# A change to a kernel

A Trainium2 kernel in raw Bass. Each change is traced through the code before it is run; then its result is given, and at the end why.

## The inputs

From the reference program:

~~~python
D_MODEL = 1024
BATCH = 1
SEQ = 128
DEPTH = 1
DEC_BATCH = 1
DEC_SEQ = 1024
PAST_LEN = 256
GRID_W = 64
N_RET_HEADS = 8
RET_DK = 64
RET_DV = 128
D_RET_QK = N_RET_HEADS * RET_DK
D_RET_V = N_RET_HEADS * RET_DV
RET_CHUNK = 128
D_CONV = 1024
CONV_W = 3
N_EXPERTS = 16
EC_CAPACITY_FACTOR = 2
EXPERT_FF = 1024
RMS_EPS = 1e-6
GN_EPS = 1e-5
ROPE_BASE = 10000.0
SPLIT_POINTS = (
    D_RET_QK,
    2 * D_RET_QK,
    2 * D_RET_QK + D_RET_V,
    2 * D_RET_QK + 2 * D_RET_V,
    2 * D_RET_QK + 2 * D_RET_V + D_CONV,
    2 * D_RET_QK + 2 * D_RET_V + 2 * D_CONV,
    2 * D_RET_QK + 2 * D_RET_V + 3 * D_CONV,
    2 * D_RET_QK + 2 * D_RET_V + 3 * D_CONV + D_MODEL,
)
D_IN_TOTAL = 2 * D_RET_QK + 2 * D_RET_V + 3 * D_CONV + 2 * D_MODEL
kernel_name = 'hybrid_retention_shortconv_ecmoe_diffusion_step'
_drawn_inputs = setup_inputs
def setup_inputs(seed: int = 0) -> dict:
    key = jax.random.key(seed)
    ks = jax.random.split(key, 26)
    f32 = jnp.float32
    def nrm(k, shape, scale):
        return jax.random.normal(k, shape, f32) * scale
    base_logit = jnp.asarray(np.log(2.0 ** (5 + np.arange(N_RET_HEADS)) - 1.0), f32)
    st_shape = (DEC_BATCH, DEPTH, N_RET_HEADS, RET_DK, RET_DV)
    return {
        'x_prompt': nrm(ks[0], (BATCH, SEQ, D_MODEL), 1.0),
        'x_sample': nrm(ks[1], (DEC_BATCH, DEC_SEQ, D_MODEL), 1.0),
        'state_ret_fwd': nrm(ks[2], st_shape, 1.0),
        'state_ret_bwd': nrm(ks[3], st_shape, 1.0),
        'c': nrm(ks[4], (DEC_BATCH, D_MODEL), 1.0),
        'c_ctx': nrm(ks[5], (D_MODEL,), 1.0),
        'w_ada': nrm(ks[6], (DEPTH, D_MODEL, 6 * D_MODEL), 0.5 * D_MODEL ** -0.5),
        'b_ada': nrm(ks[7], (DEPTH, 6 * D_MODEL), 0.02),
        'norm_pre_mix': 1.0 + nrm(ks[8], (DEPTH, D_MODEL), 0.05),
        'norm_post_mix': 1.0 + nrm(ks[9], (DEPTH, D_MODEL), 0.05),
        'norm_pre_ffn': 1.0 + nrm(ks[10], (DEPTH, D_MODEL), 0.05),
        'norm_post_ffn': 1.0 + nrm(ks[11], (DEPTH, D_MODEL), 0.05),
        'w_in': nrm(ks[12], (DEPTH, D_MODEL, D_IN_TOTAL), D_MODEL ** -0.5),
        'ret_decay_fwd': base_logit + nrm(ks[13], (DEPTH, N_RET_HEADS), 0.05),
        'ret_decay_bwd': base_logit + nrm(ks[14], (DEPTH, N_RET_HEADS), 0.05),
        'ret_norm_g': 1.0 + nrm(ks[15], (DEPTH, D_RET_V), 0.05),
        'conv_w': nrm(ks[16], (DEPTH, CONV_W, D_CONV), CONV_W ** -0.5),
        'w_ret_o': nrm(ks[17], (DEPTH, D_RET_V, D_MODEL), D_RET_V ** -0.5),
        'w_conv_o': nrm(ks[18], (DEPTH, D_CONV, D_MODEL), D_CONV ** -0.5),
        'w_o': nrm(ks[19], (DEPTH, D_MODEL, D_MODEL), D_MODEL ** -0.5),
        'w_router': nrm(ks[20], (DEPTH, D_MODEL, N_EXPERTS), D_MODEL ** -0.5),
        'w_gate': nrm(ks[21], (DEPTH, N_EXPERTS, D_MODEL, EXPERT_FF), D_MODEL ** -0.5),
        'w_up': nrm(ks[22], (DEPTH, N_EXPERTS, D_MODEL, EXPERT_FF), D_MODEL ** -0.5),
        'w_down': nrm(ks[23], (DEPTH, N_EXPERTS, EXPERT_FF, D_MODEL), EXPERT_FF ** -0.5),
    }
def setup_inputs(seed=0):
    import zlib
    import numpy as np
    out = dict(_drawn_inputs(seed))
    spreads = {}
    factors = {'norm_post_ffn': 4.006, 'ret_norm_g': 3.835}
    for name, (base, spread) in spreads.items():
        noise = np.random.default_rng([zlib.crc32(name.encode()), seed]).standard_normal(out[name].shape)
        drawn = base * np.exp(spread * noise) if base else spread * noise
        out[name] = __import__('jax').numpy.asarray(drawn.astype(out[name].dtype))
    for name, factor in factors.items():
        out[name] = (out[name] * factor).astype(out[name].dtype)
    return out
~~~

## The kernel

This version passes the check below. Parts that the changes do not touch are left out, as marked.

~~~python
from contextlib import ExitStack, contextmanager
import concourse.bass as bass
from concourse import mybir
import numpy as np
ALU = mybir.AluOpType
ACT = mybir.ActivationFunctionType
F32 = mybir.dt.float32
F32R = mybir.dt.float32r
U32 = mybir.dt.uint32
AX_X = mybir.AxisListType.X
P = 128
D = 1024
KD = D // P
CTX, LAT = 128, 1024
TOK = CTX + LAT
NT = TOK // P
HEADS, DK, DV = 8, 64, 128
PAIRS = HEADS // 2
GRID_W = 64
NB = 3
CB = TOK // NB
# ... lines 22 to 27 stand in the diff
RMS_EPS, GN_EPS = 1e-6, 1e-5
COL_G, COL_CB, COL_CC, COL_CX, COL_GA, COL_GB = 16, 24, 32, 40, 48, 56
HEAD_Q, HEAD_K, HEAD_V = 0, HEADS * DK, 2 * HEADS * DK
# ... lines 31 to 44 left out
GROUP_BANK = [2, 3, 4, 5, 2]
# ... lines 46 to 52 left out
def shape_tables():
    i = np.arange(P)
    f = np.float32
    ident = np.eye(P, dtype=f)
    diff = (i[None, :] - i[:, None]).astype(f)
# ... lines 58 to 63 stand in the diff
    c = np.arange(DK)
    where = np.where((c < 32)[None, :], (t // GRID_W)[:, None], (t % GRID_W)[:, None]).astype(f)
    ang = where * inv[c % 16][None, :]
    cos, sin = np.cos(ang).astype(f), np.sin(ang).astype(f)
# ... lines 68 to 74 stand in the diff
def parts_of(b):
    return [(0, slice(0, CTX)), (1, slice(CTX, CB))] if b == 0 else [(1, slice(b * CB, (b + 1) * CB))]
def each(eng, count, body):
    body(0)
    with eng.Fori(1, count) as i:
        body(i)
class Steps:
    def __init__(self, eng, sem):
        self.eng, self.sem, self.base, self.n = eng, sem, 0, 0
    def did(self, ins):
        ins.then_inc(self.sem, 1)
        self.n += 1
# ... lines 87 to 89 left out
    def loop(self, count, per, start=0):
        with self.eng.Fori(start, count) as i:
            before = self.n
            self.base, self.n = before + (i - start) * per, 0
            yield i
            assert self.n == per, (self.n, per)
        self.base, self.n = 0, before + (count - start) * per
    def each(self, count, per, body):
        before = self.n
        body(0)
        assert self.n - before == per, (self.n - before, per)
        with self.loop(count, per, start=1) as i:
            body(i)
    def settle_but_last(self):
        self.eng.wait_ge(self.sem, self.base + self.n - 1)
def build(nc, x_prompt, x_sample, state_f, state_b, c, c_ctx, w_ada, b_ada, n_pre_mix, n_post_mix,
          n_pre_ffn, n_post_ffn, w_in, dec_f, dec_b, gn_g, conv_w, w_ret_o, w_conv_o, w_o, w_router,
          w_gate, w_up, w_down, small_tab, rope_tab, y_prompt, y_sample, new_f, new_b):
    with ExitStack() as ctx:
        BASE = 16512
        def at(name, offset, shape, dt=F32):
            return nc.alloc_sbuf_tensor_at(name, shape, dt, offset=BASE + offset)
        def sem(name):
            return ctx.enter_context(nc.semaphore(name))
        def dram(name, shape):
            return nc.dram_tensor(name, shape, F32, kind="Internal").ap()
        FT = TOK * 4
        SL = D * 4
        A_H = 0
        A_W = 2 * KD * FT
        A_ZA = A_W + 6 * SL
        A_ZB = A_ZA + KD * FT
        A_C = A_ZB + KD * FT
# ... lines 123 to 133 left out
        off = A_C
# ... lines 135 to 143 left out
        ident = small[:, 0:P]
# ... lines 145 to 154 left out
        lg = const("lg", [P, 3, HEADS])
        lgt = const("lgt", [P, 5, 3, HEADS])
# ... lines 157 to 162 stand in the diff
        x_ms, x_rstd = stats[:, 32:32 + NT], stats[:, 48:48 + NT]
        f_ms, f_rs = x_ms, x_rstd
# ... lines 165 to 168 left out
        A_S = off
# ... lines 170 to 201 left out
        Z = A_ZA
# ... lines 203 to 209 left out
        x1 = [at(f"x1_{j}", Z + (14 + j) * SL, [P, D]) for j in range(2)]
        h2 = [at(f"h2_{j}", Z + (16 + j) * SL, [P, D]) for j in range(2)]
        h2T = at("h2T", A_S, [P, KD, P])
# ... lines 213 to 245 stand in the diff
            return aff[:, bass.ds(n, 1), 0:1, :].rearrange("p a b e -> p (a b e)")
        ps = ctx.enter_context(nc.psum_tensor("ps", [P, 8, 512], F32))
        mod_d = dram("mod_d", [2, 4 * D])
        merged_d = dram("merged_d", [KD, P, TOK])
# ... lines 250 to 256 stand in the diff
        ys = y_sample[0].rearrange("(t p) d -> t p d", p=P)
        def cols(w, j):
            return w[:, bass.ds(j * P, P)].rearrange("(k p) n -> p k n", p=P)
# ... lines 260 to 270 left out
        norm_ffn_in, g2_ready = sem("norm_ffn_in"), sem("g2_ready")
# ... lines 272 to 278 left out
        turned, t_evicted, scored, sm_ready = sem("turned"), sem("t_evicted"), sem("scored"), sem("sm_ready")
# ... lines 280 to 294 left out
        x1_ready, x1_sq, h2_ready = sem("x1_ready"), sem("x1_sq"), sem("h2_ready")
        x1_stored, h2_stored = ([sem(f"{n}{j}") for j in range(2)] for n in ("x1_stored", "h2_stored"))
        h2_turned, h2T_ready, logit_made, logit_max, logit_exp, aff_done = (
            sem(n) for n in ("h2_turned", "h2T_ready", "logit_made", "logit_max", "logit_exp", "aff_done"))
        aff_turned, affT_ready, sel_ready, sel_turned, sel_read = (
# ... lines 300 to 310 stand in the diff
        f_sq, f_rstd, f_scaled = sem("f_sq"), sem("f_rstd"), sem("f_scaled")
        y_ready, y_stored = sem("y_ready"), sem("y_stored")
# ... lines 313 to 322 left out
        def _(sp):
            for j, v in enumerate((c_ctx, c[0])):
                sp.dma_start(c_in[j * KD:(j + 1) * KD, :], v.rearrange("(r p) -> r p", p=P)).then_inc(c_landed, 16)
            sp.dma_start(small[:], small_tab[:, 0:N_SMALL]).then_inc(small_in, 16)
# ... lines 327 to 336 left out
            def load_w(i, t0, per, c_, src):
                sp.wait_ge(w_lo_done, t0 + per * i + c_ - 1)
                sp.dma_start(w_raw[:, c_ % 2], src).then_inc(w_in_s[c_ % 2], 16)
            w = w_in[0]
            sp.dma_start(rope[:], rope_tab).then_inc(rope_in, 16)
            def load_pair(i):
                for c_ in range(PANEL_UNITS):
# ... lines 344 to 346 left out
                    rows = w[2 * c_ * P:(2 * c_ + 2) * P, :].rearrange("(k p) n -> p k n", p=P)
# ... lines 348 to 396 left out
            def load_tab(j, w_):
                sp.dma_start(tabs[:, 2 * j + w_, :], mod_d[w_:w_ + 1, j * D:(j + 1) * D].broadcast_to([P, D])).then_inc(tabs_in[w_], 16)
            def load_norm(j, v):
                sp.dma_start(norm_bc[:, j, :], v[0:1, :].broadcast_to([P, D])).then_inc(tabs_in[0], 16)
# ... lines 401 to 411 left out
            def load_m(t, b, src):
                sp.wait_ge(m_lo_done, t - 1)
# ... lines 414 to 453 stand in the diff
                sp.dma_start(f_all[:, 3 * g:3 * g + 3, :], ffn_d[3 * g * P:(3 * g + 3) * P, :].rearrange("(t p) d -> p t d", p=P))\
                  .then_inc(f_in_s[g], 16)
            for t in range(NT):
                sp.wait_ge(y_ready, t + 1)
                sp.dma_start(ys[t - 1] if t else yp, y_all[:, t, :]).then_inc(y_stored, 16)
            sp.wait_ge(y_stored, 16 * NT)
        @block.gpsimd
        def _(pool):
# ... lines 462 to 495 left out
            def store_share(n):
# ... lines 497 to 499 left out
                pool.dma_start(merged_d[bass.ds(n, 1)].rearrange("a p t -> (a p) t"), merged[:]).then_inc(merged_stored, 16)
                pool.wait_ge(mod_row_ready, n + 1)
                plain(pool)
                pool.dma_start(mod_d[:, bass.ds(512 * n, 512)].rearrange("(a w) n -> a w n", a=1), mod_row[:]).then_inc(mod_row_stored, 16)
# ... lines 504 to 512 left out
            def store(t, b):
                pool.wait_ge(m_sq, t + 1)
                rstd(stats[:, 8 + b:9 + b], stats[:, 4 + b:5 + b], rms_eps[:, 0:1]).then_inc(m_rstd, 1)
                pool.wait_ge(x1_ready, t + 1)
                plain(pool)
                pool.dma_start(x1_d[bass.ds(t, 1)].rearrange("a p d -> (a p) d"), x1[b][:]).then_inc(x1_stored[b], 16)
                pool.wait_ge(x1_sq, t + 1)
                rstd(stats[:, 12 + b:13 + b], stats[:, 6 + b:7 + b], rms_eps[:, 0:1]).then_inc(x1_rstd, 1)
                pool.wait_ge(h2_ready, t + 1)
                plain(pool)
                pool.dma_start(h2_d[bass.ds(t * P, P), :], h2[b][:]).then_inc(h2_stored[b], 16)
            with pool_steps.loop(4, 4) as i:
                store(2 * i, 0)
                store(2 * i + 1, 1)
# ... lines 527 to 548 stand in the diff
                    gather(e + 1)
                pool.wait_ge(out_ready, 2 * e + 2)
                if e:
                    pool.wait_ge(added_l, 16 * e)
# ... lines 553 to 559 stand in the diff
                ts, t = slice(3 * g, 3 * g + 3), 3 * g + 2
                pool.wait_ge(f_in_s[g], 16)
                pool.tensor_tensor(y_all[:, t, :], f_all[:, t, :], g2[:, 1, :], ALU.mult).then_inc(f_scaled, 1)
                pool.wait_ge(f_sq, 3 * g + 3)
                rstd(f_rs[:, ts], f_ms[:, ts], rms_eps[:, ts]).then_inc(f_rstd, 1)
            pool.wait_ge(state_stored, 32 * PAIRS)
        @block.tensor
        def _(pe):
            def bank(b, n):
# ... lines 569 to 571 left out
            pe.transpose(bank(6, 2 * KD), c_in[:], ident[0:2 * KD, 0:2 * KD]).then_inc(front_turned, 1)
            def modulation(j):
# ... lines 574 to 576 left out
                for k in range(KD):
                    mm = pe.matmul(ps[0:2, j, :], cond[:, k, :], ada[j % 2][:, k, :], start=(k == 0), stop=(k == KD - 1))
                mm.then_inc(ada_done, 1)
            def turn_x(t):
# ... lines 581 to 583 left out
                for k in range(KD):
                    tr = pe.transpose(ps[:, 4 + 2 * (t % 2) + k // 4, (k % 4) * P:(k % 4 + 1) * P], xa[:, t, k * P:(k + 1) * P], ident)
                tr.then_inc(x_turned, 1)
# ... lines 587 to 593 left out
            for j in range(2 * KD):
                tr = pe.transpose(ps[:, 0, 2 * j:2 * j + 2], mrow[:, j // 4, (j % 4) * P:(j % 4 + 1) * P], ident[0:2, 0:2])
# ... lines 596 to 598 left out
            def project(t, slot, hi, lo, made=None):
                pe.wait_ge(w_lo_done, t + 1)
                for b in range(NB):
                    for k in range(KD):
# ... lines 603 to 608 left out
                        mm = pe.matmul(out, w_lo[:, slot, k, :], xh, start=False, stop=(k == KD - 1))
                mm.then_inc(projected, 1)
            def panel_tile(i, t, first):
# ... lines 612 to 620 left out
                for k in range(KD):
# ... lines 622 to 628 left out
                    mm = pe.matmul(out, h_lo[:, k, ts], p_hi[:, k, :], start=False, stop=(k == KD - 1))
# ... lines 630 to 753 left out
            def mix(n, b, half, first=False):
# ... lines 755 to 761 left out
                for k in range(KD):
# ... lines 763 to 767 left out
                    wh, wl = wo_hi[:, k, half * 512:half * 512 + 512], wo_lo[:, k, half * 512:half * 512 + 512]
                    pe.matmul(out, m_hi[b][:, k, :], wh, start=(k == 0), stop=False)
                    pe.matmul(out, m_hi[b][:, k, :], wl, start=False, stop=False)
                    mm = pe.matmul(out, m_lo[b][:, k, :], wh, start=False, stop=(k == KD - 1))
                if half:
                    mm.then_inc(m_made, 1)
            def turn_h2(n, b):
                pe.wait_ge(h2_ready, n + 1)
                pe.wait_ge(h2T_ready, n)
                for k in range(KD):
                    tr = pe.transpose(ps[:, 4 + k // 4, (k % 4) * P:(k % 4 + 1) * P], h2[b][:, k * P:(k + 1) * P], ident)
                tr.then_inc(h2_turned, 1)
            def route(n):
                pe.wait_ge(h2T_ready, n + 1)
                pe.wait_ge(logit_exp, n)
                for k in range(KD):
                    mm = pe.matmul(ps[:, 6, 0:EXPERTS], h2T[:, k, :], w_rt[:, k, :], start=(k == 0), stop=(k == KD - 1))
                mm.then_inc(logit_made, 1)
# ... lines 786 to 808 left out
            pe.transpose(ps[0:EXPERTS, 1, 0:P], aff[:, 0, 0, :], ident).then_inc(aff_turned, 1)
            pe.wait_ge(sel_ready, 2)
            id16, id48 = ident[0:EXPERTS, 0:EXPERTS], ident[0:E2 + EXPERTS, 0:E2 + EXPERTS]
            pe.transpose(ps[:, 4, 0:48], sel_v[:, 0:CAP_L], id48)
            pe.transpose(ps[:, 4, 48:96], sel_f[:, 0:CAP_L], id48)
            pe.transpose(ps[0:CAP_C, 4, 96:112], sel_v[0:EXPERTS, CAP_L:CAP], id16)
# ... lines 815 to 866 stand in the diff
            expert(EXPERTS - 1, True)
        @block.scalar
        def _(act):
            steps = Steps(act, act_step)
# ... lines 871 to 876 left out
            act.activation(cond[:], ps[:, 6, 0:2 * KD].rearrange("p (w k) -> p k w", w=2), ACT.Silu).then_inc(front_act, 1)
# ... lines 878 to 880 left out
            def square_x(t):
                act.wait_ge(ss_done, t)
                plain(act)
                act.activation(sq[:], xa[:, bass.ds(t, 1), :].rearrange("p a n -> p (a n)"), ACT.Square, scale=D ** -0.5,
                               accum_out=x_ms[:, bass.ds(t, 1)]).then_inc(ss_done, 1)
# ... lines 886 to 933 left out
            for b in range(NB):
# ... lines 935 to 938 left out
                with act.Fori(0, KD) as k:
                    for w_, at_ in parts_of(b):
                        ins = act.activation(h_hi[:, bass.ds(k, 1), at_], xF[:, bass.ds(k, 1), at_], ACT.Identity,
# ... lines 942 to 1037 left out
            def high_of_first(b):
                act.wait_ge(m_in[b], 16)
                ins = act.copy(m_hi[b][:, 0:KD - 1, :], m_raw[b][:, 0:KD - 1, :])
# ... lines 1041 to 1065 left out
            def square_x1(n, b):
                act.wait_ge(x1_ready, n + 1)
                act.wait_ge(m_sq, n + 1)
                act.activation(sq2[:], x1[b][:], ACT.Square, scale=D ** -0.5, accum_out=stats[:, 6 + b:7 + b]).then_inc(x1_sq, 1)
            def h2_features(n):
                act.wait_ge(h2_turned, n + 1)
                if not isinstance(n, int) or n:
                    act.wait_ge(logit_made, n)
                act.copy(h2T[:].rearrange("p (a k) n -> p a (k n)", a=2), ps[:, 4:6, :]).then_inc(h2T_ready, 1)
# ... lines 1075 to 1096 left out
                mix_step(2 * i + 4, 0, 16 * (i + 3))
            mix_step(7, 1, 16 * 5)
            mix_step(8, 0)
# ... lines 1100 to 1125 stand in the diff
                act.wait_ge(f_in_s[t // 3], 16)
                if t:
                    act.wait_ge(f_sq, t)
                act.activation(sq3[:], f_all[:, t, :], ACT.Square, scale=D ** -0.5, accum_out=f_ms[:, t:t + 1]).then_inc(f_sq, 1)
        @block.vector
        def _(dve):
            steps = Steps(dve, dve_step)
# ... lines 1133 to 1157 left out
            dve.scalar_tensor_tensor(lg[:], acc, -2.0, lg[:], ALU.mult, ALU.add).then_inc(front_dve, 1)
# ... lines 1159 to 1187 left out
            def split_panel(i, c_):
                dve.wait_ge(w_hi_done, UNITS * i + c_ + 1)
                ks = slice(2 * c_, 2 * c_ + 2)
# ... lines 1191 to 1511 left out
            def tables(w_):
                dve.wait_ge(tabs_in[w_], 16 * (3 if w_ else 5))
# ... lines 1514 to 1539 left out
            mix_step(7, 1, 1, 16 * 4)
            mix_step(8, 0, 1, 16 * 4, more=False)
# ... lines 1542 to 1547 stand in the diff
            dve.wait_ge(affT_ready, 1)
            for rows, pool_of, first, rounds in ((slice(0, EXPERTS), affT[0:EXPERTS, HALF:HALF + CTX], CAP_L, CAP_C // 8),
                                                 (slice(0, E2 + EXPERTS), affT[:, 0:HALF], 0, CAP_L // 8)):
                for r in range(rounds):
# ... lines 1552 to 1556 left out
                    settle()
                    did(dve.match_replace(pool_of, sel_v[rows, here], pool_of, -1.0))
# ... lines 1559 to 1568 stand in the diff
            dve.wait_ge(sel_flipped, 1)
            dve.tensor_tensor(val_l[:], a_v, b_v, ALU.max).then_inc(sel_read, 1)
            did(dve.tensor_tensor(spare, a_v, b_v, ALU.is_ge))
            did(dve.scalar_tensor_tensor(d, a_i, -float(HALF), b_i, ALU.add, ALU.subtract))
            settle()
# ... lines 1574 to 1601 stand in the diff
                    did(dve.tensor_tensor(y_all[:, t, :], f_all[:, t, :], g2[:, min(t, 1), :], ALU.mult))
                settle()
                dve.wait_ge(f_rstd, g + 1)
# ... lines 1605 to 1611 stand in the diff
        "conv_w", "w_ret_o", "w_conv_o", "w_o", "w_router", "w_gate", "w_up", "w_down"]
_OUTS = [(1, CTX, D), (1, LAT, D), (1, 1, HEADS, DK, DV), (1, 1, HEADS, DK, DV)]
# ... lines 1614 to 1631 left out
~~~

## The check

Each version is built for the chip and then run in the instruction-level simulator with its race detector on. The run must end, and the outputs must be finite and agree with the reference within bounds. A version can fail by a data race, a semaphore race, a deadlock, NaN or inf, wrong values, a read of memory that it has not written, or a refusal by the build. The simulator fills memory that was never written with NaN and refuses most reads of bytes that still belong to an earlier tile.

## Change 1, to the kernel above

~~~diff
--- before.py
+++ after.py
@@ -22,6 +22,7 @@
 EXPERTS = 16
 CAP_L, CAP_C = 2 * LAT // EXPERTS, 2 * CTX // EXPERTS
 CAP = CAP_L + CAP_C
+CAP_Q = D // 4
 HALF = LAT // 2
 HALF_T = HALF // P
 E2 = 2 * EXPERTS
@@ -58,6 +59,9 @@
     fwd, bwd = np.maximum(diff, 0), np.maximum(-diff, 0)
     scale = f(DK ** -0.5)
     mfwd, mbwd = (diff >= 0).astype(f) * scale, (diff <= 0).astype(f) * scale
+    spread = np.zeros((P, P), f)
+    spread[i % 32, i] = i % 32 < CAP_C
+    offset = np.where(i % 32 < CAP_C, i // 32, 4 * TOK + i).astype(f)[:, None]
     pos = np.stack([P - 1 - i, i, np.full(P, P), i + 1, P - i, np.ones(P)], 1).astype(f)
     inv = (f(10000.0) ** (-np.arange(16, dtype=f) / f(16))).astype(f)
     t = np.arange(LAT)
@@ -68,7 +72,7 @@
     sin = np.where((c % 32 < 16)[None, :], -sin, sin)
     rope = np.stack([cos, sin], 1).reshape(LAT // P, P, 2, DK).transpose(1, 0, 2, 3)
     small = np.concatenate([ident, fwd, bwd, mfwd, mbwd, pos, np.full((P, NT), -0.5, f), np.full((P, 4), GN_EPS, f),
-                            np.full((P, NT), RMS_EPS, f), ident[::-1]], 1)
+                            np.full((P, NT), RMS_EPS, f), ident[::-1], spread, offset], 1)
     return small.astype(f), rope.astype(f)
 N_POS = 6
 N_SMALL = 5 * P + N_POS + NT + 4 + NT
@@ -157,6 +161,7 @@
         zeta = const("zeta", [P, HEADS, 2])
         xi = const("xi", [P, HEADS, 2])
         gchunk = const("gchunk", [P, HEADS])
+        A_DECAY = off
         decay = const("decay", [P, HEADS, P])
         s0 = const("s0", [P, HEADS, P])
         stats = const("stats", [P, 64])
@@ -213,33 +218,45 @@
         sq2 = at("sq2", A_S + SL, [P, D])
         w_rt = at("w_rt", A_S + 2 * SL, [P, KD, EXPERTS])
         aff = at("aff", A_S + 2 * SL + 512, [P, 1 + HALF_T, 3, EXPERTS])
-        flip = at("flip", A_S + SL, [P, P])
+        flip = at("flip", A_S + SL, [P, 2 * P + 1])
         affT = at("affT", A_S + 3 * SL, [E2 + EXPERTS, HALF + CTX])
         sel_v = at("sel_v", A_S + 3 * SL + FT, [E2 + EXPERTS, CAP])
         sel_i = at("sel_i", A_S + 3 * SL + FT + 576, [E2 + EXPERTS, CAP], U32)
         sel_f = at("sel_f", A_S + 3 * SL + FT + 1152, [E2 + EXPERTS, CAP])
         A_V = A_S + 2 * SL + 1472
         val_l = at("val_l", A_V, [P, EXPERTS])
-        val_c = at("val_c", A_V + 64, [CAP_C, EXPERTS])
+        val_c = at("val_c", A_V + 64, [P, EXPERTS])
         idx_l = at("idx_l", A_V + 128, [P, EXPERTS], U32)
         idx_c = at("idx_c", A_V + 192, [CAP_C, EXPERTS], U32)
         halves = at("halves", A_V + 256, [P, 2, E2 + EXPERTS])
-        wq = [at(f"wq{j}", j * 2 * SL, [P, KD, 2 * P]) for j in range(12)]
-        xg_l = at("xg_l", Z, [P, D])
-        xg_c = at("xg_c", Z + SL, [CAP_C, D])
-        xT = at("xT", Z + 2 * SL, [P, KD, CAP])
-        sg = at("sg", Z + 2 * SL + 4608, [P, 2, CAP])
-        hid = at("hid", Z + 3 * SL + 4608, [P, KD, CAP])
-        outT = at("outT", Z + 3 * SL + 2 * 4608, [P, KD, CAP])
-        ot_l = at("ot_l", Z + 3 * SL + 3 * 4608, [P, D])
-        ot_c = at("ot_c", Z + 4 * SL + 3 * 4608, [CAP_C, D])
+        row_c = at("row_c", A_V + 640, [P, EXPERTS], U32)
+        sel_c = at("sel_c", A_V + 704, [CAP_C, 2 * EXPERTS])
+        assert A_V + 832 <= A_S + 2 * SL + 2304
+        raw = [at(f"raw{j}", j * 2 * SL, [P, 2, D]) for j in range(12)]
+        e_hi = [at(f"e_hi{j}", Z + j * 2 * SL, [P, 2, D], F32R) for j in range(4)]
+        e_lo = [at(f"e_lo{j}", Z + (8 + 2 * j) * SL, [P, 2, D], F32R) for j in range(4)]
+        xg_l = at("xg_l", Z + 16 * SL, [P, D])
+        xg_c = at("xg_c", Z + 17 * SL, [CAP_C, D])
+        x_hi = at("x_hi", A_DECAY, [P, KD, P], F32R)
+        x_lo = at("x_lo", A_DECAY + SL, [P, KD, P], F32R)
+        hid = at("hid", A_S, [P, D])
+        hT_hi = at("hT_hi", A_S + SL, [P, KD, P], F32R)
+        sg_c = at("sg_c", A_S + 2 * SL, [P, CAP_Q])
+        xc = at("xc", A_S + 2 * SL + 2304, [P, KD, 32])
+        hT_lo = at("hT_lo", A_S + 3 * SL, [P, KD, P], F32R)
+        ot_l = at("ot_l", A_S + 4 * SL, [P, D])
+        hid_c = at("hid_c", A_S + 5 * SL, [P, CAP_Q])
+        hcT = at("hcT", A_S + 5 * SL + 1024, [P, 2, P])
+        ot_c = at("ot_c", A_S + 5 * SL + 2048, [P, CAP_Q])
         zero = at("zero", A_S, [P, D])
-        g2 = at("g2", Z + 9 * SL, [P, 2, D])
-        norm_ffn = at("norm_ffn", Z + 17 * SL, [P, D])
+        assert BASE + A_S + 5 * SL + 3072 <= nc.sbuf_usable_end
+        x1_lat = at("x1_lat", 16 * SL, [P, NT - 1, D])
+        x1_ctx = at("x1_ctx", 0, [P, D])
+        g2 = at("g2", SL, [P, 2, D])
+        norm_ffn = at("norm_ffn", 3 * SL, [P, D])
+        y_all = at("y_all", 4 * SL, [P, NT, D])
+        f_all = at("f_all", Z, [P, NT, D])
         sq3 = at("sq3", Z + 16 * SL, [P, D])
-        x1_all = at("x1_all", 0, [P, NT, D])
-        f_all = at("f_all", 10 * SL, [P, NT, D])
-        y_all = at("y_all", Z, [P, NT, D])
         def aff_of(n):
             if isinstance(n, int) and n > HALF_T:
                 return aff[:, n - HALF_T, 2, :]
@@ -250,7 +267,8 @@
         z_d = dram("z_d", [HEADS, P, TOK])
         x1_d = dram("x1_d", [NT, P, D])
         h2_d = dram("h2_d", [TOK, D])
-        ffn_d = dram("ffn_d", [TOK, D])
+        ffn_d = dram("ffn_d", [TOK + P // 4, D])
+        ffn_q = ffn_d.rearrange("t (a n) -> (t a) n", a=4)
         xp = x_prompt[0]
         xs = x_sample[0].rearrange("(t p) d -> t p d", p=P)
         yp = y_prompt[0]
@@ -300,11 +318,14 @@
             sem(n) for n in ("aff_turned", "affT_ready", "sel_ready", "sel_turned", "sel_read"))
         flip_in, sel_copied, sel_flipped = sem("flip_in"), sem("sel_copied"), sem("sel_flipped")
         zero_ready, ffn_zeroed = sem("zero_ready"), sem("ffn_zeroed")
-        wq_in = [sem(f"wq_in{j}") for j in range(12)]
-        unit_made, unit_act, unit_dve = sem("unit_made"), sem("unit_act"), sem("unit_dve")
+        raw_in = [sem(f"raw_in{j}") for j in range(6)]
+        e_hi_done, e_lo_done, lat_used, raw_used = sem("e_hi_done"), sem("e_lo_done"), sem("lat_used"), sem("raw_used")
         got_l, got_c = sem("got_l"), sem("got_c")
-        xg_turned, xT_ready, out_turned, out_ready = sem("xg_turned"), sem("xT_ready"), sem("out_turned"), sem("out_ready")
-        added_l, added_c = sem("added_l"), sem("added_c")
+        xg_turned, x_hi_done, x_lo_done, ctx_turned, ctx_copied = (
+            sem(n) for n in ("xg_turned", "x_hi_done", "x_lo_done", "ctx_turned", "ctx_copied"))
+        sg_done, hid_done, hid_turned, hT_hi_done, hT_lo_done = (
+            sem(n) for n in ("sg_done", "hid_done", "hid_turned", "hT_hi_done", "hT_lo_done"))
+        out_ready, added_l, added_c = sem("out_ready"), sem("added_l"), sem("added_c")
         g2_in = sem("g2_in")
         x1_landed = sem("x1_landed")
         f_in_s = [sem(f"f_in_s{g}") for g in range(3)]
@@ -414,40 +435,39 @@
                 sp.dma_start(m_raw[b][:], merged_d[:, :, bass.ds(t * P, P)].rearrange("k p n -> p k n")).then_inc(m_in[b], 16)
                 sp.wait_ge(x1_ready, t - 1)
                 sp.dma_start(x_res[b][:], src).then_inc(xr_in[b], 16)
-            def load_unit(e, j, first):
-                w3 = (w_gate, w_up)[j % 2] if j < 8 else w_down
-                q = j // 2 if j < 8 else j - 8
+            def load_unit(e, u, first):
+                w3 = (w_gate, w_up, w_down)[u // 4]
                 if not first:
-                    sp.wait_ge(unit_made, 12 * e - 12 + j + 1)
-                sp.dma_start(wq[j][:], w3[0][bass.ds(e, 1), :, q * 2 * P:(q + 1) * 2 * P]
-                             .rearrange("a (k p) n -> p (a k) n", p=P)).then_inc(wq_in[j], 16)
+                    sp.wait_ge(raw_used, 12 * e - 12 + u + 1)
+                if not first or u >= 6:
+                    sp.wait_ge(raw_in[u % 6], 16 * (2 * e + u // 6))
+                sp.dma_start(raw[(u + 8) % 12][:], w3[0][bass.ds(e, 1), (u % 4) * 2 * P:(u % 4 + 1) * 2 * P, :]
+                             .rearrange("a (k p) n -> p (a k) n", p=P)).then_inc(raw_in[u % 6], 16)
             sp.wait_ge(wo_lo_done, KD)
-            for j in (8, 11):
-                load_unit(0, j, True)
+            for u in (0, 3):
+                load_unit(0, u, True)
             with sp.Fori(0, 3) as i:
                 for b in range(2):
                     load_m(2 * i + b + 2, b, xs[bass.ds(2 * i + b + 1, 1)].rearrange("a p d -> (a p) d"))
             load_m(8, 0, xs[7])
             sp.wait_ge(m_made, NT)
-            load_unit(0, 0, True)
             load_unit(0, 1, True)
+            load_unit(0, 2, True)
             sp.wait_ge(x1_sq, NT)
-            sp.dma_start(flip[:], small_tab[:, N_SMALL:N_SMALL + P]).then_inc(flip_in, 16)
-            for j in (*range(2, 8), 9, 10):
-                load_unit(0, j, True)
-            sp.wait_ge(h2_ready, NT)
-            sp.wait_ge(h2_turned, NT)
+            sp.dma_start(flip[:], small_tab[:, N_SMALL:N_SMALL + 2 * P + 1]).then_inc(flip_in, 16)
+            for u in range(4, 12):
+                load_unit(0, u, True)
+            with sp.Fori(1, EXPERTS) as e:
+                for u in range(12):
+                    load_unit(e, u, False)
             for b in range(2):
                 sp.wait_ge(x1_stored[b], 16 * (5 - b))
-                sp.wait_ge(h2_stored[b], 16 * (5 - b))
+            sp.wait_ge(raw_used, 12 * (EXPERTS - 1) + 8)
             for j in range(2):
                 sp.dma_start(g2[:, j, :], mod_d[j:j + 1, R_G2 * D:(R_G2 + 1) * D].broadcast_to([P, D])).then_inc(g2_in, 16)
             sp.dma_start(norm_ffn[:], n_post_ffn[0:1, :].broadcast_to([P, D])).then_inc(norm_ffn_in, 16)
-            with sp.Fori(1, EXPERTS) as e:
-                for j in range(12):
-                    load_unit(e, j, False)
-            sp.wait_ge(unit_made, 12 * (EXPERTS - 1) + 5)
-            sp.dma_start(x1_all[:], x1_d.rearrange("t p d -> p t d")).then_inc(x1_landed, 16)
+            sp.dma_start(x1_ctx[:], x1_d[0]).then_inc(x1_landed, 16)
+            sp.dma_start(x1_lat[:], x1_d[1:NT].rearrange("t p d -> p t d")).then_inc(x1_landed, 16)
             sp.wait_ge(added_l, 16 * EXPERTS)
             sp.wait_ge(added_c, 16 * EXPERTS)
             for g in range(3):
@@ -527,22 +547,25 @@
             store(8, 0)
             pool.wait_ge(logit_made, NT)
             pool.memset(zero[:], 0.0).then_inc(zero_ready, 1)
-            pool.wait_ge(zero_ready, 1)
+            pool.memset(xc[:], 0.0).then_inc(zero_ready, 1)
+            pool.wait_ge(zero_ready, 2)
             with pool.Fori(0, NT) as t:
                 plain(pool)
                 pool.dma_start(ffn_d[bass.ds(t * P, P), :], zero[:]).then_inc(ffn_zeroed, 16)
-            pool.wait_ge(ffn_zeroed, 16 * NT)
+            pool.dma_start(ffn_d[TOK:TOK + P // 4, :], zero[0:P // 4, :]).then_inc(ffn_zeroed, 16)
+            pool.wait_ge(ffn_zeroed, 16 * NT + 16)
             for b in range(2):
                 pool.wait_ge(x1_stored[b], 16 * (5 - b))
                 pool.wait_ge(h2_stored[b], 16 * (5 - b))
             def gather(e):
                 if e:
-                    pool.wait_ge(xg_turned, e)
+                    pool.wait_ge(xg_turned, 2 * e)
+                    pool.wait_ge(ctx_turned, e)
                 pool.indirect_dma_start(xg_l[:], None, h2_d, bass.IndirectOffsetOnAxis(ap=idx_l[:, e:e + 1], axis=0))\
                     .then_inc(got_l, 16)
                 pool.indirect_dma_start(xg_c[:], None, h2_d, bass.IndirectOffsetOnAxis(ap=idx_c[:, e:e + 1], axis=0))\
                     .then_inc(got_c, 16)
-            pool.wait_ge(sel_read, 4)
+            pool.wait_ge(sel_read, 5)
             gather(0)
             for e in range(EXPERTS):
                 if e + 1 < EXPERTS:
@@ -553,7 +576,7 @@
                     pool.wait_ge(added_c, 16 * e)
                 pool.indirect_dma_start(ffn_d, bass.IndirectOffsetOnAxis(ap=idx_l[:, e:e + 1], axis=0), ot_l[:], None,
                                         compute_op=ALU.add).then_inc(added_l, 16)
-                pool.indirect_dma_start(ffn_d, bass.IndirectOffsetOnAxis(ap=idx_c[:, e:e + 1], axis=0), ot_c[:], None,
+                pool.indirect_dma_start(ffn_q, bass.IndirectOffsetOnAxis(ap=row_c[:, e:e + 1], axis=0), ot_c[:], None,
                                         compute_op=ALU.add).then_inc(added_c, 16)
             pool.wait_ge(g2_ready, 2)
             for g in range(3):
@@ -815,52 +838,82 @@
             pe.transpose(ps[0:CAP_C, 4, 112:128], sel_f[0:EXPERTS, CAP_L:CAP], id16).then_inc(sel_turned, 1)
             pe.wait_ge(flip_in, 16)
             pe.wait_ge(sel_copied, 1)
-            pe.matmul(ps[:, 5, 0:2 * EXPERTS], flip[:], halves[:, :, E2:E2 + EXPERTS], start=True, stop=True).then_inc(sel_flipped, 1)
+            pe.matmul(ps[:, 5, 0:2 * EXPERTS], flip[:, 0:P], halves[:, :, E2:E2 + EXPERTS], start=True, stop=True).then_inc(sel_flipped, 1)
+            pe.wait_ge(sel_copied, 2)
+            pe.matmul(ps[:, 5, 2 * EXPERTS:4 * EXPERTS], flip[0:CAP_C, P:2 * P], sel_c[:], start=True, stop=True).then_inc(sel_flipped, 1)
             def turn_rows(e):
                 pe.wait_ge(got_l, 16 * (e + 1))
+                for half in range(2):
+                    for k in range(4 * half, 4 * half + 4):
+                        tr = pe.transpose(ps[:, 2 + half, (k % 4) * P:(k % 4 + 1) * P], xg_l[:, k * P:(k + 1) * P], ident)
+                    tr.then_inc(xg_turned, 1)
+            def turn_context(e):
                 pe.wait_ge(got_c, 16 * (e + 1))
                 for k in range(KD):
-                    pe.transpose(ps[:, 4 + k // 4, (k % 4) * P:(k % 4 + 1) * P], xg_l[:, k * P:(k + 1) * P], ident)
-                for k in range(KD):
-                    tr = pe.transpose(ps[:, 6, k * CAP_C:(k + 1) * CAP_C], xg_c[:, k * P:(k + 1) * P], id16)
-                tr.then_inc(xg_turned, 1)
-            def unit(e, j, src):
-                pe.wait_ge(wq_in[j], 16 * (e + 1))
+                    tr = pe.transpose(ps[:, 4, CAP_Q + k * CAP_C:CAP_Q + (k + 1) * CAP_C], xg_c[:, k * P:(k + 1) * P], id16)
+                return tr
+            def latent(e, u, bank0, x_h, x_l):
+                pe.wait_ge(e_lo_done, 12 * e + u + 1)
+                for kk in range(2):
+                    k = 2 * (u % 4) + kk
+                    first, last = k == 0, k == KD - 1
+                    wh, wl = e_hi[u % 4][:, kk, :], e_lo[u % 4][:, kk, :]
+                    for n in range(2):
+                        pe.matmul(ps[:, bank0 + n, :], x_h[:, k, :], wh[:, n * 512:n * 512 + 512], start=first, stop=False)
+                    for n in range(2):
+                        pe.matmul(ps[:, bank0 + n, :], x_h[:, k, :], wl[:, n * 512:n * 512 + 512], start=False, stop=False)
+                    for n in range(2):
+                        mm = pe.matmul(ps[:, bank0 + n, :], x_l[:, k, :], wh[:, n * 512:n * 512 + 512], start=False, stop=last)
+                mm.then_inc(lat_used, 1)
+            def context(u, bank, col, held):
+                for kk in range(2):
+                    k = 2 * (u % 4) + kk
+                    for j in range(4):
+                        mm = pe.matmul(ps[32 * j:32 * j + 32, bank, col:col + CAP_Q], held(k),
+                                       raw[(u + 8) % 12][:, kk, j * CAP_Q:(j + 1) * CAP_Q], start=(k == 0), stop=(k == KD - 1))
+                mm.then_inc(raw_used, 1)
+            def rows_c(k):
+                return xc[:, k, :]
+            def hidden_c(k):
+                return hcT[:, k % 2, 32 * (k // 2):32 * (k // 2) + 32]
+            def expert(e, last):
+                pe.wait_ge(ctx_copied, e + 1)
+                for u in range(4):
+                    if u % 2 == 0:
+                        pe.wait_ge(x_hi_done, 2 * e + u // 2 + 1)
+                        pe.wait_ge(x_lo_done, 2 * e + u // 2 + 1)
+                    latent(e, u, 0, x_hi, x_lo)
+                    context(u, 4, 0, rows_c)
+                for u in range(4, 8):
+                    latent(e, u, 2, x_hi, x_lo)
+                pe.wait_ge(out_ready, 2 * e)
+                for u in range(4, 8):
+                    context(u, 7, CAP_Q, rows_c)
+                for half in range(2):
+                    pe.wait_ge(hid_done, 3 * e + half + 1)
+                    for k in range(4 * half, 4 * half + 4):
+                        tr = pe.transpose(ps[:, half, (k % 4) * P:(k % 4 + 1) * P], hid[:, k * P:(k + 1) * P], ident)
+                    tr.then_inc(hid_turned, 1)
+                if not last:
+                    turn_rows(e + 1)
+                pe.wait_ge(hid_done, 3 * e + 3)
+                if not last:
+                    turn_context(e + 1)
                 for m in range(2):
-                    for k in range(KD):
-                        mm = pe.matmul(ps[:, j % 4, m * CAP:(m + 1) * CAP], wq[j][:, k, m * P:(m + 1) * P], src[:, k, :],
-                                       start=(k == 0), stop=(k == KD - 1))
-                mm.then_inc(unit_made, 1)
-            def expert(e, last):
-                pe.wait_ge(xT_ready, 2 * e + 2)
-                for j in range(8):
-                    if j < 4:
-                        pe.wait_ge(unit_act, 8 * e)
-                    elif j % 2:
-                        pe.wait_ge(unit_dve, 4 * e + (j - 3) // 2)
-                    else:
-                        pe.wait_ge(unit_act, 8 * e + (j - 2) // 2)
-                    unit(e, j, xT)
-                if not last:
-                    pe.wait_ge(out_ready, 2 * e)
-                    turn_rows(e + 1)
-                pe.wait_ge(unit_act, 8 * e + 4)
-                pe.wait_ge(unit_dve, 4 * e + 4)
-                for j in range(8, 12):
-                    unit(e, j, hid)
-                pe.wait_ge(unit_act, 8 * e + 8)
-                if not last:
-                    pe.wait_ge(xT_ready, 2 * e + 4)
-                else:
-                    pe.wait_ge(out_ready, 2 * e)
-                for k in range(KD):
-                    pe.transpose(ps[:, 4 + k // 4, (k % 4) * P:(k % 4 + 1) * P], outT[:, k, 0:CAP_L], ident)
-                for k in range(KD):
-                    tr = pe.transpose(ps[0:CAP_C, 6 + k // 4, (k % 4) * P:(k % 4 + 1) * P], outT[:, k, CAP_L:CAP], ident)
-                tr.then_inc(out_turned, 1)
+                    tr = pe.transpose(ps[:, 4, m * P:(m + 1) * P], hid_c[:, m * P:(m + 1) * P], ident)
+                tr.then_inc(ctx_turned, 1)
+                for u in range(8, 12):
+                    if u % 2 == 0:
+                        pe.wait_ge(hT_hi_done, 2 * e + (u - 8) // 2 + 1)
+                        pe.wait_ge(hT_lo_done, 2 * e + (u - 8) // 2 + 1)
+                    latent(e, u, 5, hT_hi, hT_lo)
+                    if u == 8:
+                        pe.wait_ge(ctx_copied, e + 2)
+                    context(u, 7, 0, hidden_c)
             pe.wait_ge(affT_ready, 1)
-            pe.wait_ge(sel_read, 4)
+            pe.wait_ge(sel_read, 5)
             turn_rows(0)
+            turn_context(0).then_inc(ctx_turned, 1)
             expert(0, False)
             with pe.Fori(1, EXPERTS - 1) as e:
                 expert(e, False)
@@ -1100,26 +1153,52 @@
             mix_step(9, 1)
             mix_step(10, 0, square=False)
             mix_step(11, 1, square=False)
-            def rows_to_xT(e):
-                act.wait_ge(xg_turned, e + 1)
-                act.copy(xT[:, :, 0:CAP_L], ps[:, 4:6, :].rearrange("p a (k n) -> p (a k) n", n=P)).then_inc(xT_ready, 1)
-                act.copy(xT[:, :, CAP_L:CAP], ps[:, 6, 0:KD * CAP_C].rearrange("p (k n) -> p k n", n=CAP_C)).then_inc(xT_ready, 1)
-            def unit_of(j):
-                return ps[:, j % 4, 0:2 * CAP].rearrange("p (m n) -> p m n", m=2)
+            def high(e, u):
+                act.wait_ge(raw_in[u % 6], 16 * (2 * e + u // 6 + 1))
+                if not isinstance(e, int) or 12 * e + u >= 4:
+                    act.wait_ge(lat_used, 12 * e + u - 3)
+                act.copy(e_hi[u % 4][:].rearrange("p k n -> p (k n)"), raw[(u + 8) % 12][:].rearrange("p k n -> p (k n)"))\
+                   .then_inc(e_hi_done, 1)
+            def high_rows(e):
+                for half in range(2):
+                    act.wait_ge(xg_turned, 2 * e + half + 1)
+                    act.copy(x_hi[:, 4 * half:4 * half + 4, :].rearrange("p k n -> p (k n)"), ps[:, 2 + half, :]).then_inc(x_hi_done, 1)
+            def copy_context(e, turned, rows, hidden):
+                act.wait_ge(ctx_turned, turned)
+                if rows:
+                    ins = act.copy(xc[:, :, 0:CAP_C], ps[:, 4, CAP_Q:CAP_Q + KD * CAP_C].rearrange("p (k n) -> p k n", n=CAP_C))
+                if rows and hidden:
+                    did(ins)
+                if hidden:
+                    ins = act.copy(hcT[:].rearrange("p m n -> p (m n)"), ps[:, 4, 0:CAP_Q])
+                ins.then_inc(ctx_copied, 1)
             def expert(e, last):
-                for q in range(4):
-                    act.wait_ge(unit_made, 12 * e + 2 * q + 1)
-                    act.wait_ge(unit_dve, 4 * e + q)
-                    act.activation(sg[:], unit_of(2 * q), ACT.Silu).then_inc(unit_act, 1)
+                for u in range(4, 8):
+                    high(e, u)
+                act.wait_ge(lat_used, 12 * e + 4)
+                act.wait_ge(hid_turned, 2 * e)
+                for half in range(2):
+                    act.activation(hid[:, half * 512:half * 512 + 512], ps[:, half, :], ACT.Silu).then_inc(sg_done, 1)
+                act.wait_ge(raw_used, 12 * e + 4)
+                act.wait_ge(hid_done, 3 * e)
+                act.activation(sg_c[:], ps[:, 4, 0:CAP_Q], ACT.Silu).then_inc(sg_done, 1)
+                for u in range(8, 12):
+                    high(e, u)
+                for half in range(2):
+                    act.wait_ge(hid_turned, 2 * e + half + 1)
+                    act.copy(hT_hi[:, 4 * half:4 * half + 4, :].rearrange("p k n -> p (k n)"), ps[:, half, :]).then_inc(hT_hi_done, 1)
+                copy_context(e, e + 2, not last, True)
                 if not last:
-                    rows_to_xT(e + 1)
-                act.wait_ge(out_turned, e)
-                for q in range(4):
-                    act.wait_ge(unit_made, 12 * e + 9 + q)
-                    act.copy(outT[:, 2 * q:2 * q + 2, :], unit_of(8 + q)).then_inc(unit_act, 1)
-            rows_to_xT(0)
+                    high_rows(e + 1)
+                    for u in range(4):
+                        high(e + 1, u)
+            act.wait_ge(x1_ready, NT)
+            for u in range(4):
+                high(0, u)
+            high_rows(0)
+            copy_context(0, 1, True, False)
             expert(0, False)
-            with act.Fori(1, EXPERTS - 1) as e:
+            with steps.loop(EXPERTS - 2, 1, start=1) as e:
                 expert(e, False)
             expert(EXPERTS - 1, True)
             for t in range(NT):
@@ -1542,6 +1621,10 @@
             mix_step(9, 1, 1, 16 * 5, more=False)
             mix_step(10, 0, 1, more=False, mixed=False)
             mix_step(11, 1, 1, more=False, mixed=False)
+            def low(e, u):
+                dve.wait_ge(e_hi_done, 12 * e + u + 1)
+                dve.tensor_tensor(e_lo[u % 4][:].rearrange("p k n -> p (k n)"), raw[(u + 8) % 12][:].rearrange("p k n -> p (k n)"),
+                                  e_hi[u % 4][:].rearrange("p k n -> p (k n)").bitcast(F32), ALU.subtract).then_inc(e_lo_done, 1)
             dve.wait_ge(aff_turned, 1)
             did(dve.tensor_copy(affT[0:EXPERTS, HALF:HALF + CTX], ps[0:EXPERTS, 1, 0:P]))
             dve.tensor_copy(affT[:, 0:HALF], ps[0:E2 + EXPERTS, 0, :]).then_inc(affT_ready, 1)
@@ -1559,10 +1642,14 @@
             settle()
             dve.tensor_scalar(sel_f[:, 0:CAP_L], sel_i[:, 0:CAP_L], float(CTX), None, ALU.add).then_inc(sel_ready, 1)
             dve.tensor_copy(sel_f[0:EXPERTS, CAP_L:CAP], sel_i[0:EXPERTS, CAP_L:CAP]).then_inc(sel_ready, 1)
+            for b in range(2):
+                dve.wait_ge(x1_stored[b], 16 * (5 - b))
+            for q in range(2):
+                low(0, q)
             dve.wait_ge(sel_turned, 1)
             dve.tensor_copy(halves[:], ps[:, 4, 0:96].rearrange("p (a e) -> p a e", a=2)).then_inc(sel_copied, 1)
+            dve.tensor_copy(sel_c[:], ps[0:CAP_C, 4, 96:128]).then_inc(sel_copied, 1)
             dve.tensor_copy(idx_c[:], ps[0:CAP_C, 4, 112:128]).then_inc(sel_read, 1)
-            dve.tensor_copy(val_c[:], ps[0:CAP_C, 4, 96:112]).then_inc(sel_read, 1)
             a_v, a_i, spare, d = halves[:, 0, 0:EXPERTS], halves[:, 1, 0:EXPERTS], halves[:, 0, EXPERTS:E2], halves[:, 1, EXPERTS:E2]
             b_v, b_i = ps[:, 5, 0:EXPERTS], ps[:, 5, EXPERTS:2 * EXPERTS]
             dve.wait_ge(sel_copied, 1)
@@ -1574,28 +1661,61 @@
             did(dve.tensor_tensor(d, d, spare, ALU.mult))
             settle()
             dve.scalar_tensor_tensor(idx_l[:], b_i, float(HALF), d, ALU.add, ALU.add).then_inc(sel_read, 1)
-            dve.wait_ge(sel_read, 4)
-            dve.wait_ge(g2_in, 32)
-            dve.wait_ge(norm_ffn_in, 16)
-            for w_ in range(2):
-                dve.tensor_tensor(g2[:, w_, :], g2[:, w_, :], norm_ffn[:], ALU.mult).then_inc(g2_ready, 1)
-            def expert(e):
-                for q in range(4):
-                    dve.wait_ge(unit_made, 12 * e + 2 * q + 2)
-                    dve.wait_ge(unit_act, 8 * e + q + 1)
-                    dve.tensor_tensor(hid[:, 2 * q:2 * q + 2, :],
-                                      ps[:, (2 * q + 1) % 4, 0:2 * CAP].rearrange("p (m n) -> p m n", m=2), sg[:], ALU.mult)\
-                       .then_inc(unit_dve, 1)
-                dve.wait_ge(out_turned, e + 1)
+            dve.wait_ge(sel_flipped, 2)
+            dve.tensor_copy(val_c[:], ps[:, 5, 2 * EXPERTS:3 * EXPERTS]).then_inc(sel_read, 1)
+            dve.tensor_scalar(row_c[:], ps[:, 5, 3 * EXPERTS:4 * EXPERTS], 4.0, flip[:, 2 * P:2 * P + 1], ALU.mult, ALU.add)\
+               .then_inc(sel_read, 1)
+            dve.wait_ge(sel_read, 5)
+            def low_rows(e):
+                for half in range(2):
+                    dve.wait_ge(x_hi_done, 2 * e + half + 1)
+                    ks = slice(4 * half, 4 * half + 4)
+                    dve.tensor_tensor(x_lo[:, ks, :].rearrange("p k n -> p (k n)"), ps[:, 2 + half, :],
+                                      x_hi[:, ks, :].rearrange("p k n -> p (k n)").bitcast(F32), ALU.subtract).then_inc(x_lo_done, 1)
+            def expert(e, last):
+                for u in range(4, 11):
+                    low(e, u)
+                dve.wait_ge(lat_used, 12 * e + 8)
+                for half in range(2):
+                    dve.wait_ge(sg_done, 3 * e + half + 1)
+                    hs = hid[:, half * 512:half * 512 + 512]
+                    dve.tensor_tensor(hs, ps[:, 2 + half, :], hs, ALU.mult).then_inc(hid_done, 1)
+                dve.wait_ge(raw_used, 12 * e + 8)
+                dve.wait_ge(sg_done, 3 * e + 3)
+                dve.wait_ge(ctx_turned, e + 1)
+                dve.tensor_tensor(hid_c[:], ps[:, 7, CAP_Q:2 * CAP_Q], sg_c[:], ALU.mult).then_inc(hid_done, 1)
+                for half in range(2):
+                    dve.wait_ge(hT_hi_done, 2 * e + half + 1)
+                    ks = slice(4 * half, 4 * half + 4)
+                    dve.tensor_tensor(hT_lo[:, ks, :].rearrange("p k n -> p (k n)"), ps[:, half, :],
+                                      hT_hi[:, ks, :].rearrange("p k n -> p (k n)").bitcast(F32), ALU.subtract).then_inc(hT_lo_done, 1)
+                low(e, 11)
+                if not last:
+                    low_rows(e + 1)
+                    for u in range(3):
+                        low(e + 1, u)
+                else:
+                    dve.wait_ge(g2_in, 32)
+                    dve.wait_ge(norm_ffn_in, 16)
+                    for w_ in range(2):
+                        dve.tensor_tensor(g2[:, w_, :], g2[:, w_, :], norm_ffn[:], ALU.mult).then_inc(g2_ready, 1)
+                dve.wait_ge(raw_used, 12 * e + 12)
                 dve.wait_ge(added_l, 16 * e)
                 dve.wait_ge(added_c, 16 * e)
-                dve.tensor_scalar(ot_l[:].rearrange("p (a n) -> p a n", a=2), ps[:, 4:6, :], val_l[:, bass.ds(e, 1)], None,
+                dve.tensor_scalar(ot_l[:].rearrange("p (a n) -> p a n", a=2), ps[:, 5:7, :], val_l[:, bass.ds(e, 1)], None,
                                   ALU.mult).then_inc(out_ready, 1)
-                dve.tensor_scalar(ot_c[:].rearrange("p (a n) -> p a n", a=2), ps[0:CAP_C, 6:8, :], val_c[:, bass.ds(e, 1)], None,
-                                  ALU.mult).then_inc(out_ready, 1)
-            each(dve, EXPERTS, expert)
+                dve.tensor_scalar(ot_c[:], ps[:, 7, 0:CAP_Q], val_c[:, bass.ds(e, 1)], None, ALU.mult).then_inc(out_ready, 1)
+                if not last:
+                    low(e + 1, 3)
+            for q in (2, 3):
+                low(0, q)
+            low_rows(0)
+            expert(0, False)
+            with dve.Fori(1, EXPERTS - 1) as e:
+                expert(e, False)
+            expert(EXPERTS - 1, True)
             dve.wait_ge(g2_ready, 2)
-            dve.wait_ge(x1_landed, 16)
+            dve.wait_ge(x1_landed, 32)
             for g in range(3):
                 dve.wait_ge(f_in_s[g], 16)
                 for t in (3 * g, 3 * g + 1):
@@ -1605,7 +1725,8 @@
                 for t in range(3 * g, 3 * g + 3):
                     if t % 3 == 2:
                         dve.wait_ge(f_scaled, g + 1)
-                    dve.scalar_tensor_tensor(y_all[:, t, :], y_all[:, t, :], f_rs[:, t:t + 1], x1_all[:, t, :], ALU.mult, ALU.add)\
+                    dve.scalar_tensor_tensor(y_all[:, t, :], y_all[:, t, :], f_rs[:, t:t + 1], x1_lat[:, t - 1, :] if t else x1_ctx[:],
+                                             ALU.mult, ALU.add)\
                        .then_inc(y_ready, 1)
 _INS = ["x_prompt", "x_sample", "state_ret_fwd", "state_ret_bwd", "c", "c_ctx", "w_ada", "b_ada", "norm_pre_mix",
         "norm_post_mix", "norm_pre_ffn", "norm_post_ffn", "w_in", "ret_decay_fwd", "ret_decay_bwd", "ret_norm_g",
~~~

### Trace

1. Hunks in order.
 - Constants: `CAP_Q = 256`; `small_tab` gains `spread` (128 columns) and `offset` (1 column).
 - `A_DECAY` names the start of `decay`.
 - SBUF layout: `flip` widens to 257 columns; `val_c`, `row_c`, `sel_c`; `raw[12]`, `e_hi[4]`, `e_lo[4]`; `x_hi`/`x_lo` over `decay`/`s0`; `hid`, `hT_*`, `xc`, `hcT`, `hid_c`, `ot_*`; tail buffers move.
 - DRAM: `ffn_d` gains 32 rows, with view `ffn_q`.
 - Semaphores: `raw_in[6]`, `e_hi_done`, `e_lo_done`, `lat_used`, `raw_used`, `ctx_*`, `hid_*`, `hT_*`.
 - SP: `load_unit` by row blocks, new order, `g2`/`x1` loads later.
 - Pool: `xc` memset, extra zero DMA, `gather` waits, `ffn_q` scatter.
 - PE: second spread matmul in bank 5; `latent` in banks 0–3, 5, 6; `context` in banks 4, 7.
 - ACT: `high`, `high_rows`, `copy_context`, `expert`, driven by `steps.loop`.
 - DVE: `low`, `low_rows`, `expert`, `row_c`/`val_c`; final add reads `x1_lat`/`x1_ctx`.

2. Spread table. `spread[i % 32, i]` is 1 where `i % 32 < 16`, so only rows 0..15 are used, and `flip[0:CAP_C, P:2 * P]` is [16,128] against `sel_c` [16,32]. Partition i receives slot i%32. `row_c` = 4·token + i//32 for live rows, and 4·1152 + i for dead ones, so at most 4735. `ffn_q` has 4·(1152+32) = 4736 rows. In bounds, and dead indices are unique per DMA. Closed.

3. Layout. SL = 4096 and Z = 18·SL + 6·SL = 24·SL. `raw` ends at 24·SL = Z. `e_hi` covers Z..Z+8·SL, `e_lo` to Z+16·SL, `xg_l` and `xg_c` to Z+18·SL = `A_C`. At `A_V`: `halves` 256..640, `row_c` 640..704, `sel_c` 704..832; 1472 + 832 = 2304, where `xc` begins. The regions do not overlap among live buffers. The constants below `A_S` are partly left out, so the total cannot be formed. Whether `s0` is a source of a state store, and what sits at 18..22·SL when `load_unit(0, 1, True)` and `load_unit(0, 2, True)` run after `m_made`, is also left out.

4. Does `raw` get overwritten early? For e = 1, u = 0, SP waits `raw_used` ≥ 1 and `raw_in[0]` ≥ 32. PE's `context(0)` follows `latent(0)`, which waits `e_lo_done`, hence after both ACT and DVE read the unit. Reuse is ordered. With two units per semaphore, `raw_in[u % 6] >= 16 * (2 * e + u // 6)` ensures the preceding transfer landed; the Trainium skill's DMA page warns about two DMAs in flight on one semaphore, and this wait avoids that.

5. PSUM in the expert. Banks 2,3 are refilled by `turn_rows(e + 1)` after both `hid_done` waits. Bank 4 takes `turn_context` after `hid_done` 3e+3, which follows ACT's `sg_c` read. Bank 7's up part waits `out_ready` 2e, and its down part comes after `hid_done` 3e+3. Bank 5,6 reuse is also behind `out_ready`. Each context quadrant's `start` clears only its own quadrant, and the groups in one quadrant of a bank are sequential. `hcT[:, k % 2, 32 * (k // 2):...]` matches ff = j·256 + m·128 + p. Closed.

6. Bank 5 during selection. PE: `pe.wait_ge(sel_copied, 2)`, then the spread matmul writes columns 32:64. DVE: `dve.wait_ge(sel_flipped, 1)`, then `dve.tensor_tensor(val_l[:], a_v, b_v, ALU.max)` reads columns 0:16 of the same bank. Is anything ordering the two? DVE waits for 2 only before `val_c`, after `idx_l`. The matmul waits only for the `sel_c` copy. So the PE write and the DVE reads are unordered on one bank. The PSUM page says any two engines on one bank × quadrant collide even at disjoint columns. DVE's `idx_c` copy stands between the `sel_c` copy and the wait, so an actual overlap depends on timing, and a report depends on whether the detector works by bank order or by overlap. A possible fault stays open.

7. Loop bounds of the expert loops. PE: `with pe.Fori(1, EXPERTS - 1) as e`, then `expert(EXPERTS - 1, True)`. DVE is the same. `Fori`'s second argument is an end: `sp.Fori(1, EXPERTS)` must give experts 1..15, and `each` runs `body(0)` then `Fori(1, count)`. So PE and DVE run 0, 1..14, 15.
 ACT: `with steps.loop(EXPERTS - 2, 1, start=1) as e`. Is the first argument a trip count or an end? `loop` does `self.eng.Fori(start, count)` and ends with `before + (count - start) * per`; `Steps.each` calls `self.loop(count, per, start=1)` after `body(0)`. It is an end. So ACT runs `Fori(1, 14)`, e = 1..13, then `expert(15, True)`. Expert 14 is skipped on ACT.

8. First and middle trips. ACT `expert(0)` does `high(0, 4..7)`, SiLU, `high(0, 8..11)`, `hT_hi`, the context copy, then `high_rows(1)` and `high(1, 0..3)`. DVE's `low(0, 4..10)` needs `e_hi_done` up to 11; `high(0, 11)` needs `lat_used` 8, which PE supplies after `e_lo_done` 8. No cycle. At e = 7 the same counts shift by 84, 12 per expert on each side. `did(ins)` occurs once per trip with `per` = 1, so the builder's assertion holds.

9. Last trips. ACT's e = 13 ends with `high_rows(14)` and `high(14, 0..3)`, so `e_hi_done` = 12·14 + 4 = 172. PE in expert 14 finishes `latent` u = 0..3 and reaches u = 4, which waits `e_lo_done` ≥ 173. DVE `low(14, 4)` waits `e_hi_done` ≥ 173.
 ACT is now in `expert(15)`: `high(15, 4)` waits `raw_in[4]` ≥ 16·(30 + 0 + 1) = 496. SP's `load_unit(15, 4, False)` waits `raw_used` ≥ 12·15 − 12 + 4 + 1 = 173. PE raises `raw_used` to 173 only in `context(4, ...)` of expert 14, after the `latent` that is stuck.
 ACT waits on SP, SP on PE, PE on DVE, DVE on ACT. No other instruction increments these four counts. The cycle does not depend on timing.

10. Remaining places. `gather(e)` waits `xg_turned` 2e and `ctx_turned` e, which match PE's increments. `zero_ready` counts 2 and `ffn_zeroed` 16·NT + 16, matching the added memset and DMA. In the tail, `x1_lat` covers `raw[8..11]` (units 0..3), and `x1_ctx`, `g2` and `norm_ffn` cover `raw[0..1]` (units 4, 5); SP's wait for `raw_used` 188 covers them. These hold, but the tail is not reached.

11. Weighing. The missed ACT trip for expert 14 stops the kernel on every schedule. The bank 5 access of step 6 comes earlier in the run, but counts only if the two accesses overlap or the detector judges disjoint columns by bank order. The certain fault ranks first: the run is expected to hang in expert 14, with a bank 5 conflict as the alternative.

Verdict before the run: it deadlocks (chance of passing: 3 in 100).

### Result

The version failed with a data race.

~~~text
PsumBankConflict: PSUM bank conflict (core 0): DVE READ(ps) and the earlier PE WRITE(ps) both use PSUM bank 5, partitions 0-31, and nothing orders them: the earlier instruction is PE instruction #6685 and engine DVE is only synchronized with PE instructions through #6684.
Prior Instruction I-4379 :  PE Matmult wait:S[sel_copied]>=2 out=[dt.float32@ps_set+2592:[[4096, 128], [1, 32]]] in=[dt.float32@sel_c_142_set:[[32, 16], [1, 32]], dt.float32@flip_131_set+128:[[257, 16], [1, 128]]] start_tensor_calc=True stop_tensor_calc=True tile_size=(32, 128) tile_position=(0, 0)  update:S[sel_flipped]++1
Current Instruction I-8694 : DVE TensorTensor wait:S[sel_flipped]>=1 out=[dt.float32@val_l_136_set:[[16, 128], [1, 16]]] in=[dt.float32@halves_140_set:[[96, 128], [1, 16]], dt.float32@ps_set+2560:[[4096, 128], [1, 16]]] op=AluOpType.max  update:S[sel_read]++1
~~~

## Trying a fix

Step 6 found it: PE #6685 is the spread matmul, DVE's `val_l` read waits only `sel_flipped` 1, covering PE through #6684. The read must wait for 2. Step 7's separate slip, `steps.loop(EXPERTS - 2`, skips expert 14 on ACT and needs `EXPERTS - 1`.

~~~diff
--- before.py
+++ after.py
@@ -1199,5 +1199,5 @@
             copy_context(0, 1, True, False)
             expert(0, False)
-            with steps.loop(EXPERTS - 2, 1, start=1) as e:
+            with steps.loop(EXPERTS - 1, 1, start=1) as e:
                 expert(e, False)
             expert(EXPERTS - 1, True)
@@ -1654,5 +1654,5 @@
             b_v, b_i = ps[:, 5, 0:EXPERTS], ps[:, 5, EXPERTS:2 * EXPERTS]
             dve.wait_ge(sel_copied, 1)
-            dve.wait_ge(sel_flipped, 1)
+            dve.wait_ge(sel_flipped, 2)
             dve.tensor_tensor(val_l[:], a_v, b_v, ALU.max).then_inc(sel_read, 1)
             did(dve.tensor_tensor(spare, a_v, b_v, ALU.is_ge))
~~~

Beyond the waits of the first matmul, the spread matmul needs only `sel_copied` 2, which DVE raises before the changed wait, so no cycle arises and both PE writes precede every DVE read of bank 5. With end 15, ACT runs experts 1 to 14 like PE and DVE, and `per` = 1 still holds. The remaining risk is a hidden fault in the left-out lines, such as the memory under `x_hi`, `x_lo` or the early `raw` loads. Chance of passing: 80 in 100.

The patched version passed the check.

The run confirms that both edits together pass the check; neither was run alone, nor was the patched version run on a chip. Waiting for 2 cures the conflict and keeps the change whole. It gives up any overlap of the second matmul with `val_l`, `spare`, `d` and `idx_l`, and makes the later wait for 2 redundant. Giving that matmul another bank could keep the overlap, if no left-out line uses that bank at the same time.

## Why change 1 failed

The PSUM rule decides: two engines on the same bank and partitions need an order even when their columns are disjoint, and a wait covers only the increments that it counts. Before the change bank 5 took one selection matmul, so `sel_flipped` ≥ 1 covered every PE write there, and PE's next writes to the bank stood behind `sel_read`. The change added a matmul but left that wait alone. `b_v` and `b_i` are also read by the operations for `spare`, `d` and `idx_l`, all before `dve.wait_ge(sel_flipped, 2)`.

The PSUM page of the Trainium skill says that overlapping accesses collide on a chip, with error 1004 and mostly wrong read data. Nothing in the printed code prevents overlap; whether the two overlap in time there was not run.

The second fault has its own rule: the first argument of `steps.loop` is an end, like the second argument of the former `act.Fori(1, EXPERTS - 1)`, so every engine's middle loop needs the same end.

The trace in hindsight. Step 6 found the pair and the missing order, but left the fault open: "depends on whether the detector works by bank order or by overlap". Step 11 then ranked it behind the ACT loop, so its expectation of a hang in expert 14, and the verdict, were wrong for this check. The check has a race detector, and `sel_flipped` ≥ 1 visibly does not cover the second matmul, whatever the timing. Selection precedes all experts, so the conflict is met long before expert 14. Step 6 also named only columns 0:16; `b_i` reads 16:32 of the same bank.

Steps 7 and 9 name a second fault, and their counts recheck: ACT's middle loop ends before 14, so `e_hi_done` stops at 172 while expert 14 needs 173, and `raw_used` and `raw_in[4]` close the cycle at 173 and 496. The hang was not run, because the race stopped the simulator first.

To carry over. When a change adds a second matmul to a PSUM bank and quadrant that another engine is reading, check that the reads and that matmul are ordered, for example by a reader's wait that covers the matmul or by a wait of the matmul for the reads, since disjoint columns do not separate them; rank an unordered pair early in the run above a later hang.
